# A change to a kernel

A Trainium2 kernel in Tile. Each change is traced through the code before it is run; then its result is given, and at the end why.

## The inputs

From the reference program:

~~~python
D_MODEL = 1024
BATCH = 1
SEQ = 2048
DEPTH = 2
GRID_W = 64
CTX_LEN = 256
D_CHUNK = D_MODEL // 4
D_ATTN = D_MODEL // 2
D_LRU = D_MODEL // 4
D_MIX = D_CHUNK + D_ATTN + D_LRU
CHUNK = 128
A_GROUPS = 4
A_GDIM = D_CHUNK // A_GROUPS
HEAD_DIM = 64
N_HEADS = D_ATTN // HEAD_DIM
N_KV_HEADS = N_HEADS // 4
GQA_GROUP = N_HEADS // N_KV_HEADS
D_KV = N_KV_HEADS * HEAD_DIM
Q_BLOCK = 128
ROPE_THETA = 10000.0
LRU_BLOCKS = 4
LRU_BDIM = D_LRU // LRU_BLOCKS
CONV_W = 4
LRU_C = 8.0
N_DIR = 2
IN_SPLITS = (D_CHUNK, D_CHUNK, D_CHUNK,
             D_ATTN, D_KV, D_KV, D_ATTN,
             D_LRU, D_LRU)
IN_OFFSETS = tuple(int(s) for s in np.cumsum(IN_SPLITS)[:-1])
D_IN = int(sum(IN_SPLITS))
ALPHA = (2.0 * DEPTH) ** 0.25
BETA = (8.0 * DEPTH) ** -0.25
LN_EPS = 1e-6
RMS_EPS = 1e-6
kernel_name = "hybrid_parallel_groups_dit_block"
_first_inputs = setup_inputs
_narrow_inputs = setup_inputs
~~~

The reference program's inputs, by name, type and shape:

~~~text
x: float32 [1, 2048, 1024]
c: float32 [1, 1024]
ctx: float32 [1, 256, 1024]
c_ctx: float32 [1024]
w_ada: float32 [2, 1024, 3072]
b_ada: float32 [2, 3072]
w_in: float32 [2, 1024, 2560]
a_norm_g: float32 [2, 256]
a_norm_b: float32 [2, 256]
a_ws: float32 [2, 4, 128, 128]
a_bs: float32 [2, 4, 128]
q_norm_g: float32 [2, 64]
k_norm_g: float32 [2, 64]
conv_w: float32 [2, 4, 256]
conv_b: float32 [2, 256]
lru_wr: float32 [2, 2, 4, 64, 64]
lru_br: float32 [2, 2, 256]
lru_wi: float32 [2, 2, 4, 64, 64]
lru_bi: float32 [2, 2, 256]
lru_lam: float32 [2, 2, 256]
w_o: float32 [2, 1024, 1024]
ln_g: float32 [2, 1024]
ln_b: float32 [2, 1024]
~~~

## The kernel

This version passes the check below. Parts that the changes do not touch are left out, as marked.

~~~python
import math
from contextlib import ExitStack
import concourse.bass as bass
import concourse.tile as tile
from concourse import mybir
from concourse._compat import with_exitstack
F32 = mybir.dt.float32
F16 = mybir.dt.float16
BF16 = mybir.dt.bfloat16
I32 = mybir.dt.int32
AF = mybir.ActivationFunctionType
OP = mybir.AluOpType
AX = mybir.AxisListType.X
PSUM = bass.MemoryType.PSUM
DRAM = bass.MemoryType.DRAM
D = 1024
KC = 8
SEQ = 2048
CTX = 256
TB = 256
NB = 1 + SEQ // TB
NKT = (CTX + SEQ) // 128
D_IN = 2560
ALPHA = (2.0 * 2) ** 0.25
LN_EPS = 1e-6
RMS_EPS = 1e-6
WS = 256.0
# ... lines 28 to 35 left out
):
    nc = tc.nc
    DEPTH = w_in.shape[0]
    V, S, G, T = nc.vector, nc.scalar, nc.gpsimd, nc.tensor
    cst = ctx.enter_context(tc.tile_pool(name="cst", bufs=1))
    dr = ctx.enter_context(tc.tile_pool(name="dr", bufs=1, space=DRAM))
    idF = cst.tile([128, 128], F32, name="idF")
    with tc.tile_pool(name="io", bufs=1) as p:
        iot = p.tile([128, 128], I32, name="iot")
        G.iota(iot, pattern=[[1, 128]], base=0, channel_multiplier=-1)
        V.tensor_scalar(idF, iot, 0.0, None, op0=OP.is_equal)
    idH = cst.tile([128, 128], F16, name="idH")
# ... lines 48 to 57 left out
    VX = cst.tile([128, NKT, 2, 130], F16, name="VX")
# ... lines 59 to 63 left out
    def rsq(pool, dst, src, scale, eps, n):
        t = pool.tile([128, n], F32, name="rsq_t", tag=f"rsq{n}", bufs=2)
        G.tensor_scalar(t, src, scale, eps, op0=OP.mult, op1=OP.add)
        G.tensor_tensor(dst, t, nhalf[:, :n], op=OP.pow)
    with tc.tile_pool(name="c0", bufs=1) as p, tc.tile_pool(name="c0p", bufs=1, space=PSUM) as pp:
# ... lines 69 to 71 left out
        S.activation(craw, craw, AF.Silu)
        cps = pp.tile([128, 2, KC], F32, name="cps")
        T.transpose(cps.rearrange("p i k -> p (i k)"), craw, idF[:16, :16])
        V.tensor_copy(vcs, cps.rearrange("p i k -> p k i"))
    def ada(l, js):
        with tc.tile_pool(name=f"ada{l}_{js[0]}", bufs=1, reuse_waits="tile") as p, \
                tc.tile_pool(name=f"adap{l}_{js[0]}", bufs=1, space=PSUM, reuse_waits="tile") as pp:
            for j in js:
                acc = pp.tile([2, 2, 512], F32, name="acc", tag="acc", bufs=2)
                for k in range(KC):
# ... lines 82 to 84 left out
                    for n in range(2):
                        T.matmul(acc[:, n], vcs[:, k], w[:, n], start=(k == 0), stop=(k == KC - 1))
                bt = p.tile([2, D], F32, name="bt", tag="bt", bufs=2)
                nc.scalar.dma_start(bt, rows_bcast(b_ada[l, j * D:(j + 1) * D], D, 2))
                row = p.tile([2, D], F32, name="row", tag="row", bufs=2)
                V.scalar_tensor_tensor(row, acc.rearrange("p a b -> p (a b)"), 1.0 if j == 1 else 0.0,
                                       bt, op0=OP.add, op1=OP.add)
                if j == 2:
                    nc.sync.dma_start(gate_d[l], row)
                else:
                    tp = pp.tile([128, KC, 2], F32, name="tp", tag="tp", bufs=2)
                    for k in range(KC):
                        T.transpose(tp[:, k], row[:, k * 128:(k + 1) * 128], idF[:2, :2])
                    V.tensor_copy(adaT[l][j], tp)
    GRP = {"uv": (0, 512), "ag": (512, 512), "kv": (1024, 512), "bg": (1536, 512), "cc": (2048, 512)}
    def load_w(l, g, pool, stage):
        c0, w = GRP[g]
        wh = pool.tile([128, KC, w], F16, name=f"wh_{g}")
        wl = pool.tile([128, KC, w], F16, name=f"wl_{g}")
        Wt[l][g] = (wh, wl)
        for k in range(KC):
            wf = stage()
            nc.sync.dma_start(wf, w_in[l, k * 128:(k + 1) * 128, c0:c0 + w])
            if k % 2:
                S.activation(wh[:, k], wf, AF.Copy, scale=WS)
            else:
                G.tensor_scalar(wh[:, k], wf, WS, 1.0, op0=OP.mult, op1=OP.mult)
            V.scalar_tensor_tensor(wl[:, k], wf, WS, wh[:, k], op0=OP.mult, op1=OP.subtract)
            yield
    Wt = [{} for _ in range(DEPTH)]
    def pump(gens, n):
        while n and gens:
            try:
                next(gens[0])
                n -= 1
            except StopIteration:
                gens.pop(0)
    def layer(l):
        last = l == DEPTH - 1
        x_src = x[0] if l == 0 else x1_d
        c_src = ctxt[0] if l == 0 else c1_d
        x_dst = out[0] if last else x1_d
        QSd = [dr.tile([128, 8, TB], F16, name=f"QSd{l}_{b}") for b in range(NB)]
        SBd = [dr.tile([128, 2, 512], F32, name=f"SBd{l}_{b}") for b in range(NB)]
        YAd = [dr.tile([128, 2, 2, TB], F16, name=f"YAd{l}_{b}") for b in range(NB)]
        LRd = [dr.tile([4, 128, 2, TB], F32, name=f"LRd{l}_{b}") for b in range(NB)]
        full = lambda b: b > 0 or not last
# ... lines 132 to 138 stand in the diff
            zp = st.enter_context(tc.tile_pool(name=f"zp{l}", bufs=1, reuse_waits="tile"))
            pp = st.enter_context(tc.tile_pool(name=f"zps{l}", bufs=1, space=PSUM, reuse_waits="tile"))
            prow = wp.tile([22, 128], F32, name="prow")
            nc.scalar.dma_start(prow[0:4], lru_lam[l].rearrange("d (a p) -> (d a) p", p=128))
            nc.scalar.dma_start(prow[4:8], lru_br[l].rearrange("d (a p) -> (d a) p", p=128))
            nc.scalar.dma_start(prow[8:12], lru_bi[l].rearrange("d (a p) -> (d a) p", p=128))
            nc.scalar.dma_start(prow[12:20], conv_w[l].rearrange("d (a p) -> (d a) p", p=128))
            nc.scalar.dma_start(prow[20:22], conv_b[l].rearrange("(a p) -> a p", p=128))
            tps = pp.tile([128, 512], F32, name="tps", tag="tr", bufs=2)
            T.transpose(tps[:, 0:22], prow, idF[:22, :22])
# ... lines 149 to 152 left out
            t1 = wp.tile([128, 4], F32, name="t1")
            t2 = wp.tile([128, 4], F32, name="t2")
            t3 = wp.tile([128, 4], F32, name="t3")
            S.activation(t0, pc[:, 0:4], AF.Abs)
            S.activation(t0, t0, AF.Exp, scale=-1.0)
            V.tensor_scalar(t1, t0, 2.0, None, op0=OP.add)
            V.reciprocal(t1, t1)
            V.tensor_tensor(t1, t1, t0, op=OP.mult)
            V.tensor_tensor(t2, t1, t1, op=OP.mult)
            V.memset(t3, 1.0 / 17)
            for i in range(7, -1, -1):
                V.tensor_tensor(t3, t3, t2, op=OP.mult)
                V.tensor_scalar(t3, t3, 1.0 / (2 * i + 1), None, op0=OP.add)
            V.tensor_tensor(t3, t3, t1, op=OP.mult)
            V.tensor_scalar(t3, t3, 2.0, None, op0=OP.mult)
            V.tensor_scalar(t0, pc[:, 0:4], -1.0, 0.0, op0=OP.mult, op1=OP.max)
            V.tensor_tensor(t3, t3, t0, op=OP.add)
# ... lines 170 to 172 left out
            for gi, src in enumerate((lru_wr, lru_wi)):
                for d in range(2):
                    for hb in range(2):
                        nc.scalar.dma_start(
                            lwf[hb * 64:(hb + 1) * 64, d, gi, :, hb * 64:(hb + 1) * 64],
                            src[l, d].rearrange("(a h) i j -> h i a j", h=2)[hb])
            lwh = wp.tile([128, 2, 2, 2, 128], F16, name="lwh")
            V.tensor_copy(lwh, lwf)
            lwl = wp.tile([128, 2, 2, 2, 128], F16, name="lwl")
            V.tensor_tensor(lwl, lwf, lwh, op=OP.subtract)
            wsf = zp.tile([128, 4, 128], F32, name="wsf", tag="xm", bufs=2)
            nc.scalar.dma_start(wsf, a_ws[l].rearrange("g p q -> p g q"))
            wsp = pp.tile([128, 512], F32, name="wsp", tag="tr", bufs=2)
            for g in range(4):
                T.transpose(wsp[:, g * 128:(g + 1) * 128], wsf[:, g], idF)
            wsh = wp.tile([128, 4, 128], F16, name="wsh")
            V.tensor_copy(wsh.rearrange("p g q -> p (g q)"), wsp)
            wsl = wp.tile([128, 4, 128], F16, name="wsl")
            V.tensor_tensor(wsl.rearrange("p g q -> p (g q)"), wsp, wsh.rearrange("p g q -> p (g q)"),
                            op=OP.subtract)
            bsr = wp.tile([4, 128], F32, name="bsr")
            nc.scalar.dma_start(bsr, a_bs[l])
            bsp = pp.tile([128, 512], F32, name="bsp", tag="tr", bufs=2)
            T.transpose(bsp[:, 0:4], bsr, idF[:4, :4])
            bs = wp.tile([128, 4], F32, name="bs")
            V.tensor_copy(bs, bsp[:, 0:4])
            ang = wp.tile([128, 256], F32, name="ang")
            nc.scalar.dma_start(ang, rows_bcast(a_norm_g[l], 256))
            anb = wp.tile([128, 256], F32, name="anb")
            nc.scalar.dma_start(anb, rows_bcast(a_norm_b[l], 256))
            gqk = wp.tile([128, 2, 64], F32, name="gqk")
            nc.scalar.dma_start(gqk[:, 0], rows_bcast(q_norm_g[l], 64))
            nc.scalar.dma_start(gqk[:, 1], rows_bcast(k_norm_g[l], 64))
            V.tensor_scalar(gqk[:, 0], gqk[:, 0], 0.125, None, op0=OP.mult)
            gsw = wp.tile([128, 2, 2, 2, 16], F32, name="gsw")
            gq5 = gqk.rearrange("p a (h s f) -> p a h s f", h=2, s=2)
# ... lines 209 to 238 stand in the diff
            def lru(b):
                n = TB
                rx = rxb[b]
                xr = zp.tile([128, 2, n], F32, name="xr", tag="xr")
                for cc in range(2):
                    V.tensor_scalar(xr[:, cc], rx[:, cc, 0:n], pc[:, 12 + cc:13 + cc], pc[:, 20 + cc:21 + cc],
                                    op0=OP.mult, op1=OP.add)
                    for j in range(1, 4):
                        i = 12 + 2 * j + cc
                        V.scalar_tensor_tensor(xr[:, cc], rx[:, cc, j:j + n], pc[:, i:i + 1], xr[:, cc],
                                               op0=OP.mult, op1=OP.add)
                xrh = zp.tile([128, 2, n], F16, name="xrh", tag="xrh")
# ... lines 251 to 257 stand in the diff
                        g = zp.tile([128, 2, n], F32, name=f"gt{gi}", tag=f"gt{gi}", bufs=1 + gi)
                        for cc in range(2):
                            hh, ll = lwh[:, d, gi, cc], lwl[:, d, gi, cc]
                            T.matmul(ps[:, cc], hh, xrh[:, cc], start=True, stop=False)
                            T.matmul(ps[:, cc], hh, xrl[:, cc], start=False, stop=False)
                            T.matmul(ps[:, cc], ll, xrh[:, cc], start=False, stop=True)
                            i = 4 + 4 * gi + 2 * d + cc
                            S.activation(g[:, cc], ps[:, cc], AF.Sigmoid, bias=pc[:, i:i + 1])
                        gt.append(g)
                    r, ig = gt
                    for cc in range(2):
                        G.tensor_scalar(r[:, cc], r[:, cc], sp[:, 2 * d + cc:2 * d + cc + 1], 1.0,
                                        op0=OP.mult, op1=OP.mult)
                    th = zp.tile([128, 2, n], F32, name="th", tag="th")
                    S.activation(th, r, AF.Tanh)
                    a = zp.tile([128, 2, n], F32, name="lra", tag="lra", bufs=2)
                    S.activation(a, r, AF.Exp, scale=-1.0)
                    S.activation(r, a, AF.Square)
                    V.scalar_tensor_tensor(th, r, 1.0, th, op0=OP.add, op1=OP.mult)
                    S.activation(th, th, AF.Sqrt)
                    G.tensor_tensor(ig, ig, xr, op=OP.mult)
                    bx = ig
                    V.tensor_tensor(bx, th, ig, op=OP.mult)
                    if d == 0:
                        h = zp.tile([128, 2, n], F32, name="hf", tag="hf")
                        hc = zp.tile([128, 2], F32, name="hc", tag="hc", bufs=2)
                        for cc in range(2):
                            V.tensor_tensor_scan(h[:, cc], a[:, cc], bx[:, cc],
                                                 0.0 if b == 0 else hfl[cc], op0=OP.mult, op1=OP.add)
                            hfl[cc] = hc[:, cc:cc + 1]
                        V.tensor_copy(hc, h[:, :, n - 1])
                        if full(b):
# ... lines 290 to 305 stand in the diff
                xh = zp.tile([128, KC, n], F16, name="xh", tag="xh", bufs=2)
                xl = zp.tile([128, KC, n], F16, name="xl", tag="xl", bufs=2)
                xT[b] = (xh, xl)
                xn = []
                for t in range(2):
# ... lines 311 to 317 stand in the diff
                        k = 2 * k2 + i
                        for t in range(2):
                            T.transpose(tr[:, i, t * 128:(t + 1) * 128], xn[t][:, k * 128:(k + 1) * 128], idF)
                        S.activation(xm[:, i], tr[:, i], AF.Identity, bias=adaT[l][0][:, k, ci:ci + 1],
                                     scale=adaT[l][1][:, k, ci:ci + 1])
# ... lines 323 to 448 stand in the diff
                rt = zp.tile([128, 2, 10], F32, name="rt", tag="rt")
                G.tensor_scalar(rt[:, :, h0:], ss[:, :, h0:], 1.0 / 64, RMS_EPS * WS * WS, op0=OP.mult, op1=OP.add)
                G.tensor_tensor(rs[:, :, h0:], rt[:, :, h0:],
# ... lines 452 to 460 stand in the diff
                    if b == 0:
                        if full(b):
# ... lines 463 to 474 stand in the diff
                        for (a0, a1, i) in ((0, 8, 0), (8, 10, 1)):
# ... lines 476 to 511 stand in the diff
            for b in order:
                bs_ = slice(b * TB, (b + 1) * TB)
# ... lines 514 to 521 stand in the diff
                        V.tensor_tensor_scan(hb[:, ::-1], lr[:, 2, ::-1], lr[:, 3, ::-1], hbl[cc],
                                             op0=OP.mult, op1=OP.add)
                        hbl[cc] = hb[:, 0:1]
                    G.tensor_tensor(lr[:, 0], lr[:, 0], hb, op=OP.add)
                    G.tensor_tensor(lr[:, 0], lr[:, 0], lr[:, 1], op=OP.mult)
                    S.activation(YC[:, 0, cc, bs_], lr[:, 0], AF.Copy, scale=ysc(b))
                    V.scalar_tensor_tensor(YC[:, 1, cc, bs_], lr[:, 0], ysc(b), YC[:, 0, cc, bs_],
                                           op0=OP.mult, op1=OP.subtract)
                    yield
        def att_phase():
            st = ExitStack()
            p = st.enter_context(tc.tile_pool(name=f"ap{l}", bufs=1, reuse_waits="tile"))
            wp = st.enter_context(tc.tile_pool(name=f"aw{l}", bufs=1, reuse_waits="tile"))
            YC = wp.tile([128, 2, 2, CTX + SEQ], F16, name="YC")
            pp = st.enter_context(tc.tile_pool(name=f"aps{l}", bufs=1, space=PSUM, reuse_waits="tile"))
            OH = wp.tile([128, KC, D], F16, name="OH")
            OL = wp.tile([128, KC, D], F16, name="OL")
            def wo_prep():
                for k in range(KC):
                    wf = p.tile([128, D], F32, name="wof", tag="xw", bufs=2)
                    nc.sync.dma_start(wf, w_o[l, k * 128:(k + 1) * 128])
                    yield
                    S.activation(OH[:, k], wf, AF.Copy, scale=WS)
                    V.scalar_tensor_tensor(OL[:, k], wf, WS, OH[:, k], op0=OP.mult, op1=OP.subtract)
                    yield
            gB = wp.tile([128, 2, D], F32, name="gB")
            for i in range(2 if full(0) else 1):
# ... lines 549 to 554 left out
            units = [(b, h) for b in range(1, NB) for h in range(8)]
            if full(0):
# ... lines 557 to 561 left out
            def load(b):
                QS = p.tile([128, 8, TB], F16, name="aQS", tag="aQS", bufs=2)
                nc.sync.dma_start(QS, QSd[b])
                QB = p.tile([65, 8, TB], F16, name="aQB", tag="aQB", bufs=2)
                nc.sync.dma_start(QB[0:64], QSd[b][0:64])
                blk[b] = (QS, QB)
            def load_sb(b):
                sb = p.tile([128, 2, 512], F32, name="asb", tag="asb", bufs=2)
                nc.sync.dma_start(sb, SBd[b])
                sbs[b] = sb
            def load_ya(b):
                ya = p.tile([128, 2, 2, TB], F16, name="aya", tag="aya", bufs=2)
                nc.sync.dma_start(ya, YAd[b])
                yas[b] = ya
            def maxp(u):
# ... lines 577 to 579 left out
                QS, QB = blk[b]
                kv = h // 4
# ... lines 582 to 602 left out
            def ada_dve(l2):
                one = p.tile([128, 1], F32, name="one", tag="one")
                V.memset(one, 1.0)
                for j in (1, 0, 2):
                    nci = 1 if (j == 2 and l2 == DEPTH - 1) else 2
                    gt = p.tile([128, 2, KC], F32, name="agt", tag="agt")
                    for h in range(2):
                        c0 = j * D + h * 512
# ... lines 611 to 645 left out
                    gs = p.tile([16, 128], F32, name="ags", tag="ags")
# ... lines 647 to 651 left out
            def scores(u, j):
                b, h = units[u]
                QS, QB = blk[b]
                kv = h // 4
# ... lines 656 to 660 left out
                for i in range(2):
                    kt = 2 * j + i
# ... lines 663 to 670 left out
            def attend(u, j):
                b, h = units[u]
                kv = h // 4
                npr = NKT // 2 if b else 1
                if j == 0:
                    pvs[u] = pp.tile([128, 2, 130], F32, name="pv", tag="pv", bufs=2)
                pv = pvs[u]
                Ph, Pl = pls.pop((u, j))
                for i in range(2):
                    kt = 2 * j + i
                    for t in range(2):
                        ts = slice(t * 128, (t + 1) * 128)
# ... lines 683 to 706 left out
            def wo(b):
# ... lines 708 to 710 left out
                ya = yas.pop(b)
                ci = 0 if b else 1
                src = x_src[(b - 1) * TB:b * TB] if b else c_src
                dst = x_dst[(b - 1) * TB:b * TB] if b else c1_d
                yt = p.tile([128, 2, 4, TB], F16, name="yt", tag="yt", bufs=1)
                for c2 in range(2):
# ... lines 717 to 721 left out
                    cs = slice(2 * c2, 2 * c2 + 2)
# ... lines 723 to 732 left out
                for t in range(2):
                    ts = slice(t * 128, (t + 1) * 128)
# ... lines 735 to 752 left out
                    mv = p.tile([128, 2], F32, name="amv", tag="amv", bufs=2)
                    V.bn_aggr(mv, st6)
                    rv = p.tile([128, 1], F32, name="arv", tag="arv", bufs=2)
# ... lines 756 to 758 left out
                    S.activation(r, r, AF.Identity, bias=nm, scale=rv)
                    G.tensor_tensor(r, r, lng, op=OP.mult)
                    G.tensor_tensor(r, r, lnb, op=OP.add)
                    nc.scalar.dma_start(dst[ts], r)
                    yield
# ... lines 764 to 766 left out
            steps = [(u, j) for u, (b, h) in enumerate(units) for j in range(NKT // 2 if b else 1)]
            mx = [maxp(u) for u in range(len(units))]
            def upto(u):
                while len(units) - len(mx) <= u and mx:
                    try:
                        next(mx[0])
                    except StopIteration:
                        mx.pop(0)
            fill = []
            rights = ExitStack()
            lrp = rights.enter_context(tc.tile_pool(name=f"lr{l}", bufs=1, side="right", reuse_waits="tile"))
            def fill_main():
                back, prep = lru_back(lrp, YC), wo_prep()
                for a in back:
                    yield
                    if next(prep, None) is None:
                        yield
                rights.close()
                for a in prep:
                    yield
                if not last:
                    wpool = wst.enter_context(tc.tile_pool(name=f"wpre{l}", bufs=1, side="right",
                                                           reuse_waits="tile"))
                    for a in ada_dve(l + 1):
                        yield
                    for g in PRE:
                        for a in load_w(l + 1, g, wpool, lambda: p.tile([128, 512], F32, name="wfp",
                                                                        tag="xw", bufs=2)):
                            yield
                            yield
            fill = [fill_main()]
            with tc.manual_schedule(engines={nc.tensor.engine}):
                upto(1)
                due = 0.0
                for s in range(len(steps) + LAG):
                    if s < len(steps):
# ... lines 803 to 806 left out
                        if len(units) - len(mx) < u + LOOK:
# ... lines 808 to 810 left out
                            pump(mx, n)
                    if s >= LAG:
                        attend(*steps[s - LAG])
                    pump(wos, 1)
                    if s % 3 or s < 60:
                        pump(fill, 1)
                pump(fill, 1000)
                pump(wos, 1000)
            st.close()
# ... lines 820 to 826 stand in the diff
        with ExitStack() as lctx:
            layer(l)
_INS = ['x', 'c', 'ctx', 'c_ctx', 'w_ada', 'b_ada', 'w_in', 'a_norm_g', 'a_norm_b', 'a_ws', 'a_bs',
        'q_norm_g', 'k_norm_g', 'conv_w', 'conv_b', 'lru_wr', 'lru_br', 'lru_wi', 'lru_bi', 'lru_lam',
        'w_o', 'ln_g', 'ln_b']
_OUTS = [((1, 2048, 1024), 'float32')]
def rope_table(n=SEQ, grid_w=64, theta=10000.0, nf=16):
# ... lines 834 to 837 left out
    for half, idx in enumerate((pos // grid_w, pos % grid_w)):
        ang = idx.astype(np.float32)[:, None] * inv
        co, si = np.cos(ang), np.sin(ang)
# ... lines 841 to 843 left out
def kernel(**inputs):
# ... lines 845 to 851 left out
    for name in _INS + ["rope"]:
        a = rope_table() if name == "rope" else _np.ascontiguousarray(inputs[name])
        arrays[f"in_{name}_dram"] = a
        args.append(nc.dram_tensor(f"in_{name}_dram", a.shape, _mybir.dt.from_np(a.dtype), kind="ExternalInput").ap())
    for i, (shape, dtype) in enumerate(_OUTS):
        dt = _mybir.dt.from_np(_np.dtype(dtype))
        args.append(nc.dram_tensor(f"out_{i}_dram", shape, dt, kind="ExternalOutput").ap())
# ... lines 859 to 862 left out
~~~

## The check

Each version is built for the chip and then run in the instruction-level simulator with its race detector on. The run must end, and the outputs must be finite and agree with the reference within bounds. A version can fail by a data race, a semaphore race, a deadlock, NaN or inf, wrong values, a read of memory that it has not written, or a refusal by the build. The simulator fills memory that was never written with NaN and refuses most reads of bytes that still belong to an earlier tile. Tile gives a tile its slot at its first write; tiles of one tag take their slots in the order in which the code first writes them, while other ready work may be reordered; a deadlock over slots is found when the kernel is built. The race detector takes semaphore waits and drains, with what follows from them, as order. Queue order serves between TensorE's matmuls and transposes, except in the row-tile case below; on another engine it does not order a compute instruction's write after an earlier compute instruction's read, whatever the distance. It also counts as data races, when nothing orders them, two engines on one PSUM bank and 32-partition quadrant, reads included; two matmuls from different row tiles of one tiling mode into one bank and quadrant; and two Pool instructions in which different Q7 cores both read or both write the same 16 partitions, the cores being counted from each operand's start partition. A wait on an engine's compute instruction covers its earlier compute instructions. Most reads of SBUF or PSUM bytes last written under another tensor's name are refused, padding included.

## Change 1, to the kernel above

~~~diff
--- before.py
+++ after.py
@@ -132,7 +132,7 @@
         ysc = lambda b: 2.0 ** -4 if b else 2.0 ** -8
         lp = lctx.enter_context(tc.tile_pool(name=f"lp{l}", bufs=1))
         hbl = [None, None]
-        hb0 = lp.tile([128, 2, TB], F32, name="hb0")
+        hbc = lp.tile([128, 2], F32, name="hbc")
         def z_phase():
             st = ExitStack()
             wp = st.enter_context(tc.tile_pool(name=f"zw{l}", bufs=1, reuse_waits="tile"))
@@ -209,30 +209,29 @@
             for a in range(2):
                 for s in range(2):
                     V.tensor_copy(gsw[:, a, :, s], gq5[:, a, :, 1 - s])
-            stg = ["gt0", "gt1", "lra", "th", "xr", "hf", "sag", "sg"]
+            stg = ["gt0", "gt1", "lra", "th", "xr", "hf", "sag", "sg", "sbg"]
             cnt = [0]
             def stage():
                 t = stg[cnt[0] % len(stg)]
                 cnt[0] += 1
-                return zp.tile([128, 512], F32, name="wf", tag=t, bufs=2 if t in ("gt1", "lra") else 1)
-            order = ["cc", "uv", "ag", "kv", "bg"]
+                return zp.tile([128, 512], F32, name="wf", tag=t, bufs=2 if t in ("gt1", "lra", "sag") else 1)
+            order = ["cc", "ag", "kv", "uv", "bg"]
             def ada_gate():
                 for h in range(2):
                     ps = pp.tile([2, 512], F32, name="gtp", tag="zps", bufs=4)
                     c0 = 2 * D + h * 512
                     for k in range(KC):
-                        w = stage()
+                        w = zp.tile([128, 512], F32, name="wga", tag="xm", bufs=2)
                         nc.sync.dma_start(w, w_ada[l, k * 128:(k + 1) * 128, c0:c0 + 512])
+                        yield
                         T.matmul(ps, vcs[:, k], w, start=(k == 0), stop=(k == KC - 1))
-                    bt = stage()[0:2]
+                    bt = zp.tile([2, 512], F32, name="gbt", tag="sbg")
                     nc.sync.dma_start(bt, rows_bcast(b_ada[l, c0:c0 + 512], 512, 2))
                     V.tensor_tensor(bt, bt, ps, op=OP.add)
                     nc.sync.dma_start(gate_d[l][:, h * 512:(h + 1) * 512], bt)
             for i, g in enumerate(order):
                 if g not in Wt[l]:
                     pump([load_w(l, g, wp, stage)], 100)
-                if l == 0 and i == 1:
-                    ada_gate()
             W = Wt[l]
             rxb = [None] * NB
             hfl = [None, None]
@@ -251,7 +250,12 @@
                 V.tensor_copy(xrh, xr)
                 xrl = zp.tile([128, 2, n], F16, name="xrl", tag="xrl")
                 V.tensor_tensor(xrl, xr, xrh, op=OP.subtract)
+                yield
+                yield
                 for d in range(2):
+                    if d:
+                        yield
+                        yield
                     gt = []
                     for gi in range(2):
                         ps = pp.tile([128, 2, n], F32, name="gps", tag="zc", bufs=2)
@@ -290,16 +294,27 @@
                             nc.sync.dma_start(LRd[b][0], h)
                     else:
                         if b == 0:
-                            hb = hb0
                             for cc in range(2):
-                                V.tensor_tensor_scan(hb[:, cc, ::-1], a[:, cc, ::-1], bx[:, cc, ::-1], 0.0,
+                                V.tensor_tensor_scan(th[:, cc, ::-1], a[:, cc, ::-1], bx[:, cc, ::-1], 0.0,
                                                      op0=OP.mult, op1=OP.add)
-                                hbl[cc] = hb[:, cc, 0:1]
+                                hbl[cc] = hbc[:, cc:cc + 1]
+                            V.tensor_copy(hbc, th[:, :, 0])
+                            if full(b):
+                                nc.sync.dma_start(LRd[b][2], th)
                         else:
                             nc.sync.dma_start(LRd[b][2], a)
                             nc.sync.dma_start(LRd[b][3], bx)
             n = TB
+            IW = 1.0 / WS
             xT = {}
+            side = []
+            def start(g):
+                if next(g, 0) is None:
+                    side.append(g)
+            def tick():
+                for g in list(side):
+                    if next(g, 0) == 0:
+                        side.remove(g)
             def prep(b):
                 ci = 0 if b else 1
                 src = x_src[(b - 1) * TB:b * TB] if b else c_src
@@ -311,7 +326,10 @@
                     xt = zp.tile([128, D], F32, name="xn", tag="xn", bufs=2)
                     nc.sync.dma_start(xt, src[t * 128:(t + 1) * 128])
                     xn.append(xt)
+                yield
+                yield
                 for k2 in range(KC // 2):
+                    yield
                     tr = pp.tile([128, 2, n], F32, name="tr", tag="tr", bufs=2)
                     xm = zp.tile([128, 2, n], F32, name="xm", tag="xm", bufs=2)
                     for i in range(2):
@@ -323,126 +341,59 @@
                     ks = slice(2 * k2, 2 * k2 + 2)
                     G.tensor_scalar(xh[:, ks], xm, 1.0, 1.0, op0=OP.mult, op1=OP.mult)
                     V.tensor_tensor(xl[:, ks], xm, xh[:, ks], op=OP.subtract)
-            border = list(range(NB)) if full(0) else [1, 0] + list(range(2, NB))
-            prep(border[0])
-            for bi, b in enumerate(border):
-                ci = 0 if b else 1
-                xh, xl = xT.pop(b)
-                def nat(t, g, c0=0):
-                    wh, wl = W[g]
-                    w = 512 - c0
-                    ps = pp.tile([128, 512], F32, name="zps", tag="zps", bufs=4)
-                    ts = slice(t * 128, (t + 1) * 128)
-                    for k in range(KC):
-                        T.matmul(ps[:, :w], xh[:, k, ts], wh[:, k, c0:], start=(k == 0), stop=False)
-                        T.matmul(ps[:, :w], xh[:, k, ts], wl[:, k, c0:], start=False, stop=False)
-                        T.matmul(ps[:, :w], xl[:, k, ts], wh[:, k, c0:], start=False, stop=(k == KC - 1))
-                    return ps
-                IW = 1.0 / WS
-                rx = zp.tile([128, 2, n + 3], F32, name="rx", tag="rx", bufs=2)
-                rxb[b] = rx
-                sg = zp.tile([128, 2, n], F32, name="sg", tag="sg")
-                for cc in range(4 if full(b) else 2):
-                    ps = pp.tile([128, n], F32, name="cps", tag="zc", bufs=2)
-                    cs = slice(cc * 128, (cc + 1) * 128)
-                    wh, wl = W["cc"]
-                    for k in range(KC):
-                        T.matmul(ps, wh[:, k, cs], xh[:, k], start=(k == 0), stop=False)
-                        T.matmul(ps, wh[:, k, cs], xl[:, k], start=False, stop=False)
-                        T.matmul(ps, wl[:, k, cs], xh[:, k], start=False, stop=(k == KC - 1))
-                    if cc < 2:
-                        S.activation(rx[:, cc, 2:2 + n], ps, AF.Copy, scale=IW)
-                    else:
-                        S.activation(sg[:, cc - 2], ps, AF.Silu, scale=IW)
-                if full(b):
-                    nc.sync.dma_start(LRd[b][1], sg)
-                if b <= 1:
-                    V.memset(rx[:, :, 0:2], 0.0)
-                else:
-                    V.tensor_copy(rx[:, :, 0:2], rxb[b - 1][:, :, n:n + 2])
-                    V.tensor_copy(rxb[b - 1][:, :, n + 2:n + 3], rx[:, :, 2:3])
-                if b == 0 or b == NB - 1:
-                    V.memset(rx[:, :, n + 2:n + 3], 0.0)
-                if bi == 1 - full(0):
-                    lru(0)
-                if b >= 2:
-                    lru(b - 1)
-                if b == NB - 1:
-                    lru(b)
-                if full(b):
-                    uv = zp.tile([128, 2, 512], F32, name="uv", tag="uv")
+            def nat(xT_b, t, g, c0=0):
+                xh, xl = xT_b
+                wh, wl = W[g]
+                w = 512 - c0
+                ps = pp.tile([128, 512], F32, name="zps", tag="zps", bufs=4)
+                ts = slice(t * 128, (t + 1) * 128)
+                for k in range(KC):
+                    T.matmul(ps[:, :w], xh[:, k, ts], wh[:, k, c0:], start=(k == 0), stop=False)
+                    T.matmul(ps[:, :w], xh[:, k, ts], wl[:, k, c0:], start=False, stop=False)
+                    T.matmul(ps[:, :w], xl[:, k, ts], wh[:, k, c0:], start=False, stop=(k == KC - 1))
+                return ps
+            def gmlp(b, uv, sag):
+                mv = zp.tile([128, 2, 2], F32, name="mv", tag="mv")
+                for t in range(2):
+                    s6 = zp.tile([128, 6], F32, name="s6", tag="s6", bufs=2)
+                    V.bn_stats(s6, uv[:, t, 256:512])
+                    V.bn_aggr(mv[:, t], s6)
+                rv = zp.tile([128, 2], F32, name="rv", tag="rv")
+                rsq(zp, rv, mv[:, :, 1], 1.0, LN_EPS, 2)
+                for t in range(2):
+                    V.tensor_scalar(uv[:, t, 256:512], uv[:, t, 256:512], mv[:, t, 0:1], rv[:, t:t + 1],
+                                    op0=OP.subtract, op1=OP.mult)
+                vv = uv[:, :, 256:512]
+                G.tensor_tensor(vv, vv, ang[:, None, :].to_broadcast([128, 2, 256]), op=OP.mult)
+                G.tensor_tensor(vv, vv, anb[:, None, :].to_broadcast([128, 2, 256]), op=OP.add)
+                vh = zp.tile([128, 2, 256], F16, name="vh", tag="vh")
+                G.tensor_scalar(vh, vv, 1.0, 1.0, op0=OP.mult, op1=OP.mult)
+                vl = zp.tile([128, 2, 256], F16, name="vl", tag="vl")
+                V.tensor_tensor(vl, vv, vh, op=OP.subtract)
+                G.tensor_tensor(sag, sag, uv[:, :, 0:256], op=OP.mult)
+                for _ in range(3):
+                    yield
+                ga = pp.tile([128, 4, 2, 64], F32, name="ga", tag="zps", bufs=4)
+                for g in range(4):
+                    gs = slice(g * 64, (g + 1) * 64)
+                    T.matmul(ga[:, g], wsh[:, g], vh[:, :, gs], start=True, stop=False)
+                    T.matmul(ga[:, g], wsh[:, g], vl[:, :, gs], start=False, stop=False)
+                    T.matmul(ga[:, g], wsl[:, g], vh[:, :, gs], start=False, stop=True)
+                for g in range(4):
+                    gs = slice(g * 64, (g + 1) * 64)
+                    V.scalar_tensor_tensor(sag[:, :, gs], ga[:, g], bs[:, g:g + 1], sag[:, :, gs],
+                                           op0=OP.add, op1=OP.mult)
+                yield
+                yield
+                yt = pp.tile([128, 2, n], F32, name="yt", tag="tr", bufs=2)
+                for cc in range(2):
                     for t in range(2):
-                        ps = nat(t, "uv")
-                        S.activation(uv[:, t], ps, AF.Gelu_apprx_tanh, scale=IW)
-                    mv = zp.tile([128, 2, 2], F32, name="mv", tag="mv")
-                    for t in range(2):
-                        s6 = zp.tile([128, 6], F32, name="s6", tag="s6", bufs=2)
-                        V.bn_stats(s6, uv[:, t, 256:512])
-                        V.bn_aggr(mv[:, t], s6)
-                    rv = zp.tile([128, 2], F32, name="rv", tag="rv")
-                    rsq(zp, rv, mv[:, :, 1], 1.0, LN_EPS, 2)
-                    for t in range(2):
-                        V.tensor_scalar(uv[:, t, 256:512], uv[:, t, 256:512], mv[:, t, 0:1], rv[:, t:t + 1],
-                                        op0=OP.subtract, op1=OP.mult)
-                    vv = uv[:, :, 256:512]
-                    G.tensor_tensor(vv, vv, ang[:, None, :].to_broadcast([128, 2, 256]), op=OP.mult)
-                    G.tensor_tensor(vv, vv, anb[:, None, :].to_broadcast([128, 2, 256]), op=OP.add)
-                    vh = zp.tile([128, 2, 256], F16, name="vh", tag="vh")
-                    G.tensor_scalar(vh, vv, 1.0, 1.0, op0=OP.mult, op1=OP.mult)
-                    vl = zp.tile([128, 2, 256], F16, name="vl", tag="vl")
-                    V.tensor_tensor(vl, vv, vh, op=OP.subtract)
-                if bi + 1 < NB:
-                    prep(border[bi + 1])
-                qk = [zp.tile([128, 10, 64], F32, name=f"qk{t}", tag="qk", bufs=2) for t in range(2)]
-                ss = zp.tile([128, 2, 10], F32, name="ss", tag="ss")
-                if full(b):
-                    sag = zp.tile([128, 2, 256], F32, name="sag", tag="sag")
-                    for t in range(2):
-                        ps = nat(t, "ag")
-                        S.activation(sag[:, t], ps[:, 0:256], AF.Silu, scale=IW)
-                        S.copy(qk[t][:, 0:4].rearrange("p a b -> p (a b)"), ps[:, 256:512])
-                    ga = pp.tile([128, 4, 2, 64], F32, name="ga", tag="zps", bufs=4)
-                    for g in range(4):
-                        gs = slice(g * 64, (g + 1) * 64)
-                        T.matmul(ga[:, g], wsh[:, g], vh[:, :, gs], start=True, stop=False)
-                        T.matmul(ga[:, g], wsh[:, g], vl[:, :, gs], start=False, stop=False)
-                        T.matmul(ga[:, g], wsl[:, g], vh[:, :, gs], start=False, stop=True)
-                    G.tensor_tensor(sag, sag, uv[:, :, 0:256], op=OP.mult)
-                    for g in range(4):
-                        gs = slice(g * 64, (g + 1) * 64)
-                        V.scalar_tensor_tensor(sag[:, :, gs], ga[:, g], bs[:, g:g + 1], sag[:, :, gs],
-                                               op0=OP.add, op1=OP.mult)
-                    yt = pp.tile([128, 2, n], F32, name="yt", tag="tr", bufs=2)
-                    for cc in range(2):
-                        for t in range(2):
-                            T.transpose(yt[:, cc, t * 128:(t + 1) * 128], sag[:, t, cc * 128:(cc + 1) * 128], idF)
-                    ya = zp.tile([128, 2, 2, n], F16, name="ya", tag="ya")
-                    S.activation(ya[:, 0], yt, AF.Copy, scale=ysc(b))
-                    V.scalar_tensor_tensor(ya[:, 1], yt, ysc(b), ya[:, 0], op0=OP.mult, op1=OP.subtract)
-                    nc.sync.dma_start(YAd[b], ya)
-                for t in range(2):
-                    kt = 2 * b + t
-                    c0 = 0 if full(b) else 256
-                    ps = nat(t, "kv", c0)
-                    o = 256 - c0
-                    if full(b):
-                        S.copy(qk[t][:, 4:10].rearrange("p a b -> p (a b)"), ps[:, 0:384])
-                    else:
-                        S.copy(qk[t][:, 8:10].rearrange("p a b -> p (a b)"), ps[:, 0:128])
-                    pv = ps[:, o + 128:o + 256].rearrange("p (a b) -> p a b", b=64)
-                    S.activation(VX[:, kt, :, 64:128], pv, AF.Copy, scale=IW)
-                    V.scalar_tensor_tensor(VX[:, kt, :, 0:64], pv, IW, VX[:, kt, :, 64:128],
-                                           op0=OP.mult, op1=OP.subtract)
-                    h0 = 0 if full(b) else 8
-                    sq = zp.tile([128, 10, 64], F32, name="sq", tag="t1")
-                    S.activation(sq[:, h0:], qk[t][:, h0:], AF.Square)
-                    V.tensor_reduce(ss[:, t, h0:], sq[:, h0:], axis=AX, op=OP.add)
-                if full(b):
-                    for t in range(2):
-                        sbg = zp.tile([128, 512], F32, name="sbg", tag="sbg")
-                        ps = nat(t, "bg")
-                        S.activation(sbg, ps, AF.Silu, scale=IW)
-                        nc.sync.dma_start(SBd[b][:, t], sbg)
+                        T.transpose(yt[:, cc, t * 128:(t + 1) * 128], sag[:, t, cc * 128:(cc + 1) * 128], idF)
+                ya = zp.tile([128, 2, 2, n], F16, name="ya", tag="ya")
+                S.activation(ya[:, 0], yt, AF.Copy, scale=ysc(b))
+                V.scalar_tensor_tensor(ya[:, 1], yt, ysc(b), ya[:, 0], op0=OP.mult, op1=OP.subtract)
+                nc.sync.dma_start(YAd[b], ya)
+            def heads(b, qk, ss):
                 h0 = 0 if full(b) else 8
                 nh = 10 - h0
                 rs = zp.tile([128, 2, 10], F32, name="rs", tag="rs")
@@ -452,9 +403,9 @@
                                 nhalf[:, 0:2 * nh].rearrange("p (a b) -> p a b", a=2), op=OP.pow)
                 if full(b):
                     QS = zp.tile([128, 8, n], F16, name="QS", tag="QS")
+                kcs, qcs = [], []
                 for t in range(2):
                     q = qk[t]
-                    kt = 2 * b + t
                     qn = q[:, h0:]
                     V.tensor_tensor(qn, qn, rs[:, t, h0:, None].to_broadcast([128, nh, 64]), op=OP.mult)
                     t1 = zp.tile([128, 10, 64], F32, name="t1", tag="t1")
@@ -463,12 +414,12 @@
                             V.tensor_tensor(t1[:, 0:8], q[:, 0:8], gqk[:, 0:1].to_broadcast([128, 8, 64]), op=OP.mult)
                         V.tensor_tensor(t1[:, 8:10], q[:, 8:10], gqk[:, 1:2].to_broadcast([128, 2, 64]), op=OP.mult)
                     else:
-                        rp = zp.tile([128, 2, 64], F32, name="rp", tag="rp", bufs=2)
+                        rp = zp.tile([128, 2, 64], F32, name="rp", tag="rp")
                         r0 = (b - 1) * TB + t * 128
-                        nc.scalar.dma_start(rp, rope[r0:r0 + 128])
-                        ct = zp.tile([128, 2, 64], F32, name="ct", tag="ct", bufs=2)
+                        nc.sync.dma_start(rp, rope[r0:r0 + 128])
+                        ct = zp.tile([128, 2, 64], F32, name="ct", tag="ct")
                         G.tensor_tensor(ct, rp[:, 0:1].to_broadcast([128, 2, 64]), gqk, op=OP.mult)
-                        sn = zp.tile([128, 2, 64], F32, name="sn", tag="sn", bufs=2)
+                        sn = zp.tile([128, 2, 64], F32, name="sn", tag="sn")
                         G.tensor_tensor(sn, rp[:, 1:2].to_broadcast([128, 2, 64]),
                                         gsw.rearrange("p a h s f -> p a (h s f)"), op=OP.mult)
                         t2 = zp.tile([128, 10, 64], F32, name="t2", tag="t2")
@@ -476,36 +427,128 @@
                             w = a1 - a0
                             V.tensor_tensor(t1[:, a0:a1], q[:, a0:a1], ct[:, i:i + 1].to_broadcast([128, w, 64]),
                                             op=OP.mult)
-                            qv = q[:, a0:a1].rearrange("p a (h s f) -> p (a h) s f", h=2, s=2)
-                            t2v = t2[:, a0:a1].rearrange("p a (h s f) -> p a h s f", h=2, s=2)
+                            qv = q[:, a0:a1].rearrange("p a (h s f) -> p a h s f", h=2, s=2)
+                            tv = t2[:, a0:a1].rearrange("p a (h s f) -> p a h s f", h=2, s=2)
                             snv = sn[:, i].rearrange("p (h s f) -> p h s f", h=2, s=2)
                             for s in range(2):
-                                G.tensor_tensor(
-                                    t2[:, a0:a1].rearrange("p a (h s f) -> p a h s f", h=2, s=2)[:, :, :, s],
-                                    q[:, a0:a1].rearrange("p a (h s f) -> p a h s f", h=2, s=2)[:, :, :, 1 - s],
-                                    snv[:, None, :, s].to_broadcast([128, w, 2, 16]), op=OP.mult)
+                                G.tensor_tensor(tv[:, :, :, s], qv[:, :, :, 1 - s],
+                                                snv[:, None, :, s].to_broadcast([128, w, 2, 16]), op=OP.mult)
                         V.tensor_tensor(t1, t1, t2, op=OP.add)
-                    kc = zp.tile([128, 2, 3, 64], F16, name="kc", tag="kc")
+                    kc = zp.tile([128, 2, 3, 64], F16, name="kc", tag="kc", bufs=2)
                     V.tensor_copy(kc[:, :, 0:2], t1[:, 8:10, None].to_broadcast([128, 2, 2, 64]))
                     V.tensor_tensor(kc[:, :, 2], t1[:, 8:10], kc[:, :, 0], op=OP.subtract)
+                    kcs.append(kc)
                     if full(b):
-                        qc = zp.tile([128, 8, 2, 64], F16, name="qc", tag="qc")
+                        qc = zp.tile([128, 8, 2, 64], F16, name="qc", tag="qc", bufs=2)
                         V.tensor_copy(qc[:, :, 0], t1[:, 0:8])
                         V.tensor_tensor(qc[:, :, 1], t1[:, 0:8], qc[:, :, 0], op=OP.subtract)
+                        qcs.append(qc)
+                yield
+                yield
+                for t in range(2):
+                    yield
+                    kt = 2 * b + t
                     ts = slice(t * 128, (t + 1) * 128)
-                    if full(b):
-                        qp = pp.tile([128, 8, 128], F16, name="qp", tag="tr", bufs=2)
-                        for h in range(8):
-                            T.transpose(qp[:, h], qc[:, h].rearrange("p a b -> p (a b)"), idH)
-                        S.copy(QS[:, :, ts], qp)
+                    kc = kcs[t]
                     kp = pp.tile([128, 2, 2, 128], F16, name="kp", tag="tr", bufs=2)
                     for j in range(2):
                         T.transpose(kp[:, 0, j], kc[:, j, 0:2].rearrange("p a b -> p (a b)"), idH)
                         T.transpose(kp[0:64, 1, j], kc[:, j, 2], idH)
                     S.copy(KK[:, :, kt], kp[:, 0])
                     S.copy(KB[0:64, :, kt], kp[0:64, 1])
+                    if full(b):
+                        qp = pp.tile([128, 8, 128], F16, name="qp", tag="tr", bufs=2)
+                        for h in range(8):
+                            T.transpose(qp[:, h], qcs[t][:, h].rearrange("p a b -> p (a b)"), idH)
+                        S.copy(QS[:, :, ts], qp)
                 if full(b):
                     nc.sync.dma_start(QSd[b], QS)
+            def block(b, bi):
+                xh, xl = xTb = xT.pop(b)
+                if bi + 1 < NB:
+                    start(prep(border[bi + 1]))
+                rx = zp.tile([128, 2, n + 3], F32, name="rx", tag="rx", bufs=2)
+                rxb[b] = rx
+                sg = zp.tile([128, 2, n], F32, name="sg", tag="sg")
+                wh, wl = W["cc"]
+                for cc in range(4 if full(b) else 2):
+                    ps = pp.tile([128, n], F32, name="cps", tag="zc", bufs=2)
+                    cs = slice(cc * 128, (cc + 1) * 128)
+                    for k in range(KC):
+                        T.matmul(ps, wh[:, k, cs], xh[:, k], start=(k == 0), stop=False)
+                        T.matmul(ps, wh[:, k, cs], xl[:, k], start=False, stop=False)
+                        T.matmul(ps, wl[:, k, cs], xh[:, k], start=False, stop=(k == KC - 1))
+                    if cc < 2:
+                        S.activation(rx[:, cc, 2:2 + n], ps, AF.Copy, scale=IW)
+                    else:
+                        S.activation(sg[:, cc - 2], ps, AF.Silu, scale=IW)
+                    if cc == 1:
+                        if b <= 1:
+                            V.memset(rx[:, :, 0:2], 0.0)
+                        else:
+                            V.tensor_copy(rx[:, :, 0:2], rxb[b - 1][:, :, n:n + 2])
+                            V.tensor_copy(rxb[b - 1][:, :, n + 2:n + 3], rx[:, :, 2:3])
+                        if b == 0 or b == NB - 1:
+                            V.memset(rx[:, :, n + 2:n + 3], 0.0)
+                        if bi == 1 - full(0):
+                            start(lru(0))
+                        if b >= 2:
+                            start(lru(b - 1))
+                    if cc % 2:
+                        tick()
+                if full(b):
+                    nc.sync.dma_start(LRd[b][1], sg)
+                qk = [zp.tile([128, 10, 64], F32, name=f"qk{t}", tag="qk", bufs=2) for t in range(2)]
+                ss = zp.tile([128, 2, 10], F32, name="ss", tag="ss")
+                if full(b):
+                    sag = zp.tile([128, 2, 256], F32, name="sag", tag="sag", bufs=2)
+                    for t in range(2):
+                        ps = nat(xTb, t, "ag")
+                        S.activation(sag[:, t], ps[:, 0:256], AF.Silu, scale=IW)
+                        S.copy(qk[t][:, 0:4].rearrange("p a b -> p (a b)"), ps[:, 256:512])
+                        tick()
+                if b == NB - 1:
+                    start(lru(b))
+                h0 = 0 if full(b) else 8
+                for t in range(2):
+                    kt = 2 * b + t
+                    c0 = 0 if full(b) else 256
+                    ps = nat(xTb, t, "kv", c0)
+                    o = 256 - c0
+                    S.copy(qk[t][:, (4 if full(b) else 8):10].rearrange("p a b -> p (a b)"), ps[:, 0:o + 128])
+                    pv = ps[:, o + 128:o + 256].rearrange("p (a b) -> p a b", b=64)
+                    S.activation(VX[:, kt, :, 64:128], pv, AF.Copy, scale=IW)
+                    V.scalar_tensor_tensor(VX[:, kt, :, 0:64], pv, IW, VX[:, kt, :, 64:128],
+                                           op0=OP.mult, op1=OP.subtract)
+                    sq = zp.tile([128, 10, 64], F32, name="sq", tag="t1")
+                    S.activation(sq[:, h0:], qk[t][:, h0:], AF.Square)
+                    V.tensor_reduce(ss[:, t, h0:], sq[:, h0:], axis=AX, op=OP.add)
+                    tick()
+                start(heads(b, qk, ss))
+                if full(b):
+                    uv = zp.tile([128, 2, 512], F32, name="uv", tag="uv")
+                    for t in range(2):
+                        ps = nat(xTb, t, "uv")
+                        S.activation(uv[:, t], ps, AF.Gelu_apprx_tanh, scale=IW)
+                        tick()
+                    start(gmlp(b, uv, sag))
+                    for t in range(2):
+                        sbg = zp.tile([128, 512], F32, name="sbg", tag="sbg")
+                        ps = nat(xTb, t, "bg")
+                        S.activation(sbg, ps, AF.Silu, scale=IW)
+                        nc.sync.dma_start(SBd[b][:, t], sbg)
+                        tick()
+            border = list(range(NB)) if full(0) else [1, 0] + list(range(2, NB))
+            with tc.manual_schedule(engines={nc.tensor.engine}):
+                pump([prep(border[0])], 100)
+                for bi, b in enumerate(border):
+                    if l == 0 and bi == 1:
+                        start(ada_gate())
+                    block(b, bi)
+                    while bi + 1 < NB and border[bi + 1] not in xT:
+                        tick()
+                while side:
+                    tick()
             st.close()
         def lru_back(p, YC):
             order = ([0] if full(0) else []) + list(range(NB - 1, 0, -1))
@@ -514,8 +557,8 @@
                 for cc in range(2):
                     lr = p.tile([128, 4, TB], F32, name="lr", tag="lr", bufs=2)
                     if b == 0:
-                        nc.sync.dma_start(lr[:, 0:2], LRd[b][0:2, :, cc].rearrange("a p t -> p a t"))
-                        hb = hb0[:, cc]
+                        nc.sync.dma_start(lr[:, 0:3], LRd[b][0:3, :, cc].rearrange("a p t -> p a t"))
+                        hb = lr[:, 2]
                     else:
                         nc.sync.dma_start(lr, LRd[b][:, :, cc].rearrange("a p t -> p a t"))
                         hb = p.tile([128, TB], F32, name="hb", tag=f"hb{cc}", bufs=2)
@@ -820,7 +863,7 @@
         z_phase()
         wst.close()
         att_phase()
-    PRE = ("cc", "uv")
+    PRE = ("cc", "ag")
     wst = ExitStack()
     ada(0, (0, 1))
     for l in range(DEPTH):
~~~

### Trace

1. The hunks, in order.
 - `hb0` becomes `hbc`, [128,2] F32.
 - `stg` gains "sbg" and "sag" gets bufs=2. `order` changes. `ada_gate` becomes a generator, with `wga` on tag "xm" and `gbt` on tag "sbg".
 - `lru` gains yields. For b=0 the backward scan writes `th`, is copied to `hbc`, and goes to `LRd[b][2]`.
 - `side`, `start` and `tick` appear. `prep` gains 2 + 4 yields.
 - `nat`, `gmlp` and `heads` become functions or generators. rp/ct/sn drop to one buffer and kc/qc rise to two.
 - `block` replaces the loop body. A driver runs with the tensor queue in code order.
 - `lru_back` reads `LRd[0][0:3]` for b=0. `PRE` becomes ("cc","ag").

2. `hbc`. `hbl[cc] = hbc[:, cc:cc + 1]` is assigned first, and `V.tensor_copy(hbc, th[:, :, 0])` writes both columns in the same generator step. `lru_back` reads it a phase later. With full(0), rows 0, 1 and 2 of `LRd[0]` are written by the h, sg and th DMAs. Without full(0), `order` in `lru_back` omits block 0, so row 2 is not read. The names match.

3. SBUF change per partition: hb0 −2048, hbc +32 (8 bytes, padded), sag +2048, kc +768, qc +2048, rp/ct/sn −1536, which is +1312 bytes. The total cannot be formed because lines are left out. The growth is small. PSUM stays at zps 4 + zc 2 + tr 2 = 8 banks.

4. `start` and `tick`. A bare `yield` returns None, so `next(g, 0) is None` appends the generator; an exhausted one returns 0 and is removed. `list(side)` keeps insertion order. The bookkeeping holds.

5. `ada_gate` in layer 0, started before block 1. Could its `gtp`, kept open across 8 ticks, starve "zps"? `gtp` holds one of four slots and the `nat` tiles and `gmlp`'s `ga` use the other three. Slots come from a free pool: the old code needed that too, since with border [1, 0, 2] `rx` of block 2 had to take block 0's slot while block 1's was still read. Each `wga` is consumed at the next tick, before the following one is written, so "xm" moves. Matmul 7 and the first `gbt` come at tick 8 of block 1 (cc 2, ag 2, kv 2, uv 2), ahead of that block's `sbg`. The second comes at tick 16, the sixth of block 2, also between `sbg` tiles. No slot cycle appears, and the generator finishes in block 2, before the phase closes.

6. Ticks in a full block: cc=1, cc=3, then two each for ag, kv, uv and bg, which is 10.
 - `prep` is advanced by `start` to its first yield, needs 6 more resumes and ends at tick 6. The next block then finds all eight k planes issued.
 - `heads`, started after kv, ends after 4 ticks, at the end of bg.
 - `gmlp` needs 5: two in bg, three in the next block. Its reads of `uv` are all before its first yield, and `sag` has two buffers.
 - `lru(b-1)` starts at cc=1 and ends at its fourth tick, the second ag tick. In the last block `lru(8)` starts only after that.
 Layer 0 has full(0) true, border 0..8 and every block full, so nothing is short there.

7. Layer 1. `full = lambda b: b > 0 or not last` gives full(0) false and border = [1, 0, 2, ..., 8]. Block 1 (bi=0) is full and completes `prep(0)`. Block 0 (bi=1) starts `prep(2)`. Its loop is `range(2)`, so only cc=1 ticks; ag, uv and bg are skipped; kv ticks twice. That is 3 ticks.
 - `start`: xn loads, first yield.
 - Tick 1: second yield.
 - Tick 2: the yield at k2=0.
 - Tick 3: the k2=0 work, which writes planes 0 and 1 of xh and xl, then the yield at k2=1.
 Planes 2 to 7 are not yet issued.

8. Does the driver's wait loop finish them? It is `while bi + 1 < NB and border[bi + 1] not in xT: tick()`. In `prep`, `xT[b] = (xh, xl)` stands before `xn = []`, ahead of every yield. So `2 in xT` is true from `start` onward, and the loop runs zero times. The guard tests registration, not completion.

9. Block 2 follows. `xh, xl = xTb = xT.pop(b)`, then `start(prep(border[3]))`, then cc=0 with `T.matmul(ps, wh[:, k, cs], xh[:, k], ...)` for k = 0..7 and the same with `xl`. No tick precedes these; the first is after cc=1. For k=2 the matmul is therefore recorded before any write to `xh[:, 2]` of this tile. Dependencies come from accesses already recorded, so no read-after-write edge can exist. Instead the later G and V writes in `prep(2)` acquire a wait on these matmuls. TensorE is under `manual_schedule`, so the transposes that feed planes 2 to 7 also stand behind the cc=0 and cc=1 matmuls. The read precedes the write on every schedule.

10. What do those bytes hold? Tags "xh" and "xl" have bufs=2. In layer 1 the tiles are xh(1), xh(0), xh(2), so xh(2) takes a used slot, its k2=0 write having claimed it. Planes 2 to 7 have 6 × 256 × 2 = 3072 bytes per partition last written as an earlier tile. The simulator refuses such a read; it does not pass on stale numbers.

11. Could a slot deadlock stop the build first? `prep(3)` writes `xn` (bufs=2) only after prep(2)'s transposes release it. Those come at ticks 1 to 3 of block 2, `prep(2)` precedes `prep(3)` in `side`, and prep(3)'s first transposes are at tick 3, after prep(2)'s last. `lru(1)` writes `xr` (one buffer) while `lru(0)` still owes d=1. That work is emitted at the next tick and does not depend on lru(1). `heads(0)` ends at block 2's fourth tick, before `heads(2)` writes kc. No cycle is found.

12. New operands. The `heads` multiplies are SBUF, on Pool and on V. The `gmlp` PSUM reads are on V and S, with one PSUM input each. `qp` and `kp` are F16 transposes of F16 data, as the identity `idH` is. Nothing there calls for a refusal.

13. Weighing. Layer 0 traces clean and no build refusal or slot cycle is found. The certain fault is block 2 of layer 1, which multiplies planes 2 to 7 of xh and xl before `prep(2)` has issued them. The expected failure is a refused read of bytes still belonging to an earlier tile. A slot cycle found at build is the less likely alternative.

Verdict before the run: it reads memory that it has not written, or goes out of bounds (chance of passing: 4 in 100).

### Result

The version read memory that it had not written, or went out of bounds.

~~~text
RuntimeError: Attempt to read data for sbuf tensor xh_21833 (id: 2503) accessed memory that's potentially conflicting with
  - xh_21300 (line 321, id: 2452)
~~~

## Trying a fix

Steps 7 to 10 found this: the message's read of `xh_21833`, conflicting with the earlier tile `xh_21300`, fits block 2 of layer 1 consuming planes not yet issued. The wait loop needs a mark of completion, so `xT[b]` has to be set after the last plane.

~~~diff
--- before.py
+++ after.py
@@ -321,5 +321,4 @@
                 xh = zp.tile([128, KC, n], F16, name="xh", tag="xh", bufs=2)
                 xl = zp.tile([128, KC, n], F16, name="xl", tag="xl", bufs=2)
-                xT[b] = (xh, xl)
                 xn = []
                 for t in range(2):
@@ -342,4 +341,5 @@
                     G.tensor_scalar(xh[:, ks], xm, 1.0, 1.0, op0=OP.mult, op1=OP.mult)
                     V.tensor_tensor(xl[:, ks], xm, xh[:, ks], op=OP.subtract)
+                xT[b] = (xh, xl)
             def nat(xT_b, t, g, c0=0):
                 xh, xl = xT_b
~~~

`xT` now gains block 2 only when all eight planes are issued, so the loop after block 0 of layer 1 runs three more ticks. Those also finish `lru(0)` and advance `heads(0)` before block 2, in an order that opens no slot cycle by the printed code. Full blocks end `prep` at tick 6 and keep their order. What remains is a race or wrong value that the refused read hid. Chance of passing: 77 in 100.

The patched version passed the check.

The run confirms that registration before the last plane was the fault; the patched version was not run on a chip. The patch cures it: the driver now holds block 2 of layer 1 back until all eight planes are issued. It gives up no part of the change, and the full blocks keep their ticks. The driver could instead wait until the `prep` generator has left `side`.

## Why change 1 failed

Tile draws a read-after-write dependency only from accesses already recorded, so a read must not be issued before the write whose data it needs. Before the change `prep` was a plain function: `prep(border[bi + 1])` issued every plane before the loop went on, and an early `xT[b] = (xh, xl)` did no harm. As a generator, `prep` needs a mark of completion.

A chip would be harmed: by the code, the matmuls precede, on the in-order tensor stream, the transposes that feed the writes of planes 2 to 7, so for those planes they would multiply an earlier block's data (not run).

The trace in hindsight. Steps 7 to 10 decided it. Recounted, the 3 ticks of block 0 in layer 1, the 6 resumes `prep` needs after `start`, the 10 ticks of a full block and 6 × 256 × 2 = 3072 bytes hold.

The first result settles step 11's doubt: no slot cycle stopped the build. Step 3 left the space total open, resting on left-out lines; the build went through. The patched version passed too, so the rest of the change holds under the check.

To carry over. When straight-line code becomes a generator, check that the test by which a consumer waits becomes true only after the last write that the consumer reads; where nothing waits, count the resumes available in the shortest iteration.
